# A change to a kernel

A Trainium2 kernel in raw Bass. Each change is traced through the code before it is run; then its result is given, and at the end why.

## The inputs

From the reference program:

~~~python
D_MODEL = 1024
BATCH = 1
SEQ = 2048
DEPTH = 1
CHUNK = 64
N_META = 16
HEAD_DIM = 64
N_Q_HEADS = 16
N_KV_HEADS = 2
Q_PER_KV = N_Q_HEADS // N_KV_HEADS
ATTN_WIDTH = N_Q_HEADS * HEAD_DIM
KV_WIDTH = N_KV_HEADS * HEAD_DIM
WINDOW = 128
WINDOW_CHUNKS = WINDOW // CHUNK
ROT_DIM = HEAD_DIM // 4
ROPE_THETA = 500000.0
POOL_WINDOWS = (2, 4, 8, 16)
N_POOL_GROUPS = len(POOL_WINDOWS)
POOL_WIDTH = D_MODEL
POOL_GROUP_DIM = POOL_WIDTH // N_POOL_GROUPS
MIX_WIDTH = ATTN_WIDTH + POOL_WIDTH
SPLIT_SIZES = (ATTN_WIDTH, KV_WIDTH, KV_WIDTH, ATTN_WIDTH, POOL_WIDTH, POOL_WIDTH)
IN_WIDTH = sum(SPLIT_SIZES)
SPLIT_POINTS = tuple(int(s) for s in np.cumsum(SPLIT_SIZES)[:-1])
EPS = 1e-6
NEG_INF = -1e30
kernel_name = "hymba_swa_sink_pool_hybrid"
_drawn_inputs = setup_inputs
def setup_inputs(seed: int = 0) -> dict:
    key = jax.random.key(seed)
    ks = jax.random.split(key, 9)
    f32 = jnp.float32
    x = jax.random.normal(ks[0], (BATCH, SEQ, D_MODEL), f32)
    meta_tokens = jax.random.normal(ks[1], (N_META, D_MODEL), f32)
    norm_gain = 1.0 + 0.02 * jax.random.normal(ks[2], (DEPTH, D_MODEL), f32)
    w_in = jax.random.normal(ks[3], (DEPTH, D_MODEL, IN_WIDTH), f32) * (D_MODEL ** -0.5)
    attn_sinks = jax.random.normal(ks[4], (DEPTH, N_Q_HEADS), f32)
    w_pool = jax.random.normal(ks[5], (DEPTH, N_POOL_GROUPS, POOL_GROUP_DIM, POOL_GROUP_DIM), f32) * (POOL_GROUP_DIM ** -0.5)
    pool_scale = 1.0 + 0.1 * jax.random.normal(ks[6], (DEPTH, POOL_WIDTH), f32)
    w_out = jax.random.normal(ks[7], (DEPTH, MIX_WIDTH, D_MODEL), f32) * (MIX_WIDTH ** -0.5)
    final_norm_gain = 1.0 + 0.02 * jax.random.normal(ks[8], (D_MODEL,), f32)
    return {"x": x, "meta_tokens": meta_tokens, "norm_gain": norm_gain, "w_in": w_in,
            "attn_sinks": attn_sinks, "w_pool": w_pool, "pool_scale": pool_scale,
            "w_out": w_out, "final_norm_gain": final_norm_gain}
def setup_inputs(seed=0):
    import zlib
    import numpy as np
    out = dict(_drawn_inputs(seed))
    spreads = {}
    factors = {'meta_tokens': 2.77, 'norm_gain': 5.472, 'attn_sinks': 8.0, 'final_norm_gain': 2.996}
    for name, (base, spread) in spreads.items():
        noise = np.random.default_rng([zlib.crc32(name.encode()), seed]).standard_normal(out[name].shape)
        drawn = base * np.exp(spread * noise) if base else spread * noise
        out[name] = jnp.asarray(drawn.astype(out[name].dtype))
    for name, factor in factors.items():
        out[name] = (out[name] * factor).astype(out[name].dtype)
    return out
~~~

## The kernel

This version passes the check below. Parts that the changes do not touch are left out, as marked.

~~~python
from contextlib import ExitStack
import numpy as np
import concourse.bass as bass
from concourse import mybir
F32 = mybir.dt.float32
F32R = mybir.dt.float32r
ACT = mybir.ActivationFunctionType
ALU = mybir.AluOpType
AXX = mybir.AxisListType.X
P = 128
D = 1024
KT = D // P
SEQ = 2048
META = 16
CH = 64
HD = 64
HALVES = 2
TOK = SEQ // HALVES
NTT = TOK // P
NCH = TOK // CH
TB = 512
NTB = TOK // TB
HT = 8
PT = 8
NG = 4
KEYS = META + 2 * CH
KPITCH = KEYS + META
# ... lines 28 to 34 stand in the diff
GROUP_BLOCKS = 6
B_BLOCKS = NG * GROUP_BLOCKS
C_STEPS = HT + PT
TG = 2
# ... lines 39 to 43 left out
def build(nc, x, meta, wa, wb, wp, wo, gain_n, gain_f, consts, ident_d, rot, rot_meta, out):
    ctx = ExitStack()
    with ctx:
# ... lines 47 to 49 left out
        def at(offset, name, shape, dt=F32):
            return nc.alloc_sbuf_tensor_at(name, shape, dt, offset=offset)
        def place(name, shape, dt=F32):
            size = 4 * int(np.prod(shape[1:]))
            offset = cursor[0]
            cursor[0] += (size + 31) // 32 * 32
            return at(offset, name, shape, dt), offset
        zh, zh_at = place("zh", [P, NTT, KT, P], F32R)
        zl, zl_at = place("zl", [P, NTT, KT, P], F32R)
        rows_in = [at(offset + 4 * TPG * D, name, [P, TPG, D]) for name, offset in (("rows0", zh_at), ("rows1", zl_at))]
        gates, g_at = place("gates", [P, HT, TOK])
# ... lines 61 to 63 left out
        qk, qk_at = place("qk", [P, NCH, 1 + HT, CH])
        gates = at(g_at, "gates_all", [P, HT + PT, TOK])
        wraw, _ = place("wraw", [P, 2, 1024])
        wsplit, _ = place("wsplit", [P, 2, 2, 1024], F32R)
        plh, pool_at = place("plh", [P, 2, TOK], F32R)
        pll, _ = place("pll", [P, 2, TOK], F32R)
# ... lines 70 to 74 left out
        r_at = cursor[0]
        pth, pth_at = place("pth", [P, 2, TB], F32R)
        ptl, _ = place("ptl", [P, 2, TB], F32R)
        probs = at(pth_at, "probs", [P, 4, 2 * KEYS])
# ... lines 79 to 88 stand in the diff
        assert cursor[0] <= r_at + 4 * 4096
        xr = at(r_at, "xr", [P, 4, D])
        cursor[0] = r_at + 4 * 4096
        ubuf, u_at = place("ubuf", [P, PRE + TOK])
        rotsrc = at(u_at, "rotsrc", [P, TOK])
        gsh = at(u_at, "gsh", [P, 2, TB], F32R)
        wsum, wsum_at = place("wsum", [P, META + TOK])
# ... lines 96 to 103 stand in the diff
        ident, _ = place("ident", [P, P])
        halo, _ = place("halo", [P, PT, META])
        zm, _ = place("zm", [P, KT, 2, META], F32R)
        cst, _ = place("cst", [P, 32])
        rotm, _ = place("rotm", [P, 2, META])
        stat, _ = place("stat", [P, 72])
        small, _ = place("small", [P, 16])
        assert cursor[0] <= 229344, cursor[0]
        sinks, pscale = cst[:, 10:18], cst[:, 18:26]
        wh, wl = wsplit[:, :, 0, :], wsplit[:, :, 1, :]
        mx, negm, sarg, esink = (stat[:, 8 * i:8 * i + 8] for i in range(4))
        den, dsum, rden, pgate = (stat[:, 8 * i:8 * i + 8] for i in range(4, 8))
# ... lines 116 to 119 left out
        ps = ctx.enter_context(nc.psum_tensor("ps", [P, 8, TB], F32))
        OB, SPARE, PB = 4, 5, (6, 7)
        def sem(name):
            return ctx.enter_context(nc.semaphore(name))
        ident_in = sem("ident_in")
        const_in = sem("const_in")
        meta_in = sem("meta_in")
        gn_first, gn_in = sem("gn_first"), sem("gn_in")
        gf_in = sem("gf_in")
        rot_tab = sem("rot_tab")
        x_first = [sem(f"x_first{i}") for i in range(4)]
        x_in = [sem(f"x_in{i}") for i in range(4)]
        res_in = sem("res_in")
        w_in = [sem(f"w_in{i}") for i in range(2)]
        out_last = sem("out_last")
        out_done = [sem(f"out_done{i}") for i in range(TG)]
        zm_step = sem("zm_step")
        z_ssq, z_std, z_rstd, z_norm, z_t, z_hi, z_lo = (sem("z_" + n) for n in ("ssq", "std", "rstd", "norm", "t", "hi", "lo"))
        w_hi, w_lo, c_used = sem("w_hi"), sem("w_lo"), sem("c_used")
        pb_done = [sem(f"pb_done{i}") for i in range(2)]
        pb_free = [sem(f"pb_free{i}") for i in range(2)]
        rot_in, rot_sw, rot_sin, rot_cos, rot_done = (sem("rot_" + n) for n in ("in", "sw", "sin", "cos", "done"))
        v_in, v_t, v_tok = sem("v_in"), sem("v_t"), sem("v_tok")
        vmm_r, vm_t, vm_hi, vm_done = sem("vmm_r"), sem("vm_t"), sem("vm_hi"), sem("vm_done")
        m_prod, m_sb, m_done, m_ev = sem("m_prod"), sem("m_sb"), sem("m_done"), sem("m_ev")
        km_sw, km_chain, km_done = sem("km_sw"), sem("km_chain"), sem("km_done")
        tanh_r = sem("tanh_r")
        s_done, s_mask, s_max, s_negm, s_sarg, s_exp = (sem("s_" + n) for n in ("done", "mask", "max", "negm", "sarg", "exp"))
# ... lines 148 to 154 stand in the diff
        c_done, h_add = sem("c_done"), sem("h_add")
        f_ssq, f_std, f_rstd, f_out = sem("f_ssq"), sem("f_std"), sem("f_rstd"), sem("f_out")
        zero_r = sem("zero_r")
        eps_r = sem("eps_r")
        psc_r = sem("psc_r")
# ... lines 160 to 164 left out
            return BLOCKS * h + A_TILES + B_BLOCKS + C_STEPS * tg + e
        def use_a(h, a):
            return USES * h + a
        def use_b(h, g, r):
            return USES * h + A_TILES + GROUP_BLOCKS * g + r
        LAST_BLOCK = BLOCKS * HALVES - 1
        CREDIT = 1
        def settle(eng):
            eng.wait_ge(const_in, 32)
        def z_bank(t):
            return PB[0] if t == 3 else 2 * (t % 3)
        def slot_free(eng, h, pos):
            if isinstance(pos, int) and pos == 2:
                eng.wait_ge(pb_done[0], USES * h + 2)
            elif not isinstance(pos, int) or pos > 2:
                eng.wait_ge(pb_done[1], USES * h + pos - 1)
            elif h > 0:
                slot_free_c(eng, h - 1, TG, pos)
        def slot_free_c(eng, h, tg, e):
            if not isinstance(e, int) or e >= 2:
                eng.wait_ge(c_used, (TG * h + tg) * (C_STEPS - 1) + e - 1)
            elif tg == 0:
                eng.wait_ge(pb_done[1], USES * (h + 1) + e - 1)
            elif e == 0:
# ... lines 189 to 196 left out
        def _(sp):
# ... lines 198 to 224 left out
            for t in range(TPG):
                sp.wait_ge(f_out, NTT * (HALVES - 1) + TPG + t + 1)
                sp.dma_start(out[HALVES - 1, TPG + t], rows[1][:, t, :]).then_inc(out_last, 16)
            sp.wait_ge(out_last, 16 * TPG)
# ... lines 229 to 240 stand in the diff
                gp.dma_start(cos_t[:, :], rot[h, 0]).then_inc(rot_tab, 16)
                gp.dma_start(sin_t[:, :], rot[h, 1]).then_inc(rot_tab, 16)
            def store_rows(h, tg):
                with pool.Fori(0, TPG) as t:
                    pool.wait_ge(f_out, NTT * h + TPG * tg + t + 1)
                    gp.dma_start(out[h, TPG * tg + t], rows[tg][:, t, :]).then_inc(out_done[tg], 16)
            for h in range(HALVES):
                for t in range(4, NTT):
                    pool.wait_ge(z_t, NTT * h + t - 4 + 1)
                    gp.dma_start(xr[:, t - 4, :], x[h, t]).then_inc(x_in[t - 4], 16)
# ... lines 251 to 255 left out
                def times_cos(r):
                    settle(pool)
                    pool.wait_ge(rot_sw, r + 1)
                    gp.tensor_tensor(rotsrc[:, :], rotsrc[:, :], cos_t[:, :], ALU.mult).then_inc(rot_cos, 1)
                times_cos((1 + HT) * h)
                if h == 0:
                    pool.wait_ge(km_sw, 1)
                    gp.tensor_tensor(km[:, :], km[:, :], rotm[:, 0, :], ALU.mult).then_inc(km_chain, 1)
                    gp.tensor_tensor(kms[:, :], kms[:, :], rotm[:, 1, :], ALU.mult).then_inc(km_chain, 1)
                    pool.wait_ge(km_chain, 2)
                    gp.tensor_tensor(km[:, :], km[:, :], kms[:, :], ALU.add).then_inc(km_chain, 1)
# ... lines 267 to 279 stand in the diff
                    last.then_inc(vmm_r, 1)
                if h > 0:
                    store_rows(h - 1, TG - 1)
                with pool.Fori(0, HT) as j:
                    times_cos((1 + HT) * h + 1 + j)
                pool.wait_ge(rot_done, (1 + HT) * (h + 1))
                gp.memset(ubuf[:, 0:PRE - META], 0.0).then_inc(u_halo, 1)
                with pool.Fori(0, NCH // 2) as pair:
# ... lines 288 to 309 stand in the diff
                pool.wait_ge(vw_lo, NCH * (h + 1))
                pool.wait_ge(pb_done[1], USES * (h + 1))
                pool.wait_ge(o_done, NCH * (h + 1) + CREDIT)
                gp.dma_start(gainf[:, :], gain_f).then_inc(gf_in, 16)
                if h + 1 < HALVES:
                    gp.dma_start(gainn[:, :], gain_n).then_inc(gn_in, 16)
                    load_tables(h + 1)
                for tg in range(TG):
                    for t in range(TPG):
                        pool.wait_ge(c_used, (TG * h + tg) * (C_STEPS - 1) + 3 * t + 1)
                        gp.dma_start(rows_in[tg][:, t, :], x[h, TPG * tg + t]).then_inc(res_in, 16)
                        if tg == 0 and h + 1 < HALVES:
                            pool.wait_ge(c_used, (TG * h + tg) * (C_STEPS - 1) + 3 * t + 2)
                            gp.dma_start(xr[:, t, :], x[h + 1, t]).then_inc(x_in[t], 16)
                        if tg == 1:
                            pool.wait_ge(f_out, NTT * h + t + 1)
                            gp.dma_start(out[h, t], rows[0][:, t, :]).then_inc(out_done[0], 16)
                pool.wait_ge(c_used, (TG * h + 1) * (C_STEPS - 1) + HT + 1)
                gp.dma_start(gainf1[:, :], gain_f).then_inc(gf_in, 16)
# ... lines 329 to 331 left out
        def _(act):
            sc = nc.scalar
            def split_hi(h, pos, slot, size=1024):
# ... lines 335 to 341 left out
                sc.activation(wh[:, slot, 0:size], wraw[:, slot, 0:size], ACT.Copy).then_inc(w_hi, 1)
            def square(src, junk, acc):
                return sc.activation(junk, src, ACT.Square, scale=1.0 / 32.0, accum_out=acc)
            def z_head(h, t):
# ... lines 346 to 351 left out
                sc.activation(std[:, t % 4:t % 4 + 1], ssq[:, t % 4:t % 4 + 1], ACT.Sqrt, bias=epst).then_inc(z_std, 1)
            def z_tail(h, t):
                act.wait_ge(z_t, NTT * h + t + 1)
                sc.activation(zh[:, t, :, :].rearrange("p k t -> p (k t)"),
                              ps[:, z_bank(t):z_bank(t) + 2, :].rearrange("p b n -> p (b n)"), ACT.Copy).then_inc(z_hi, 1)
            def final_stats(h, t, spill=junk[:, :]):
# ... lines 358 to 361 left out
                sc.activation(f_sd[:, t % 4:t % 4 + 1], f_ss[:, t % 4:t % 4 + 1], ACT.Sqrt, bias=epst).then_inc(f_std, 1)
            def copy_meta(count):
                act.wait_ge(m_prod, count + 1)
                sc.activation(mprod[0:2 * META, :], ps[0:2 * META, SPARE, 0:2 * P], ACT.Copy).then_inc(m_sb, 1)
            for h in range(HALVES):
# ... lines 367 to 388 left out
                def copy_v(h, tb):
                    act.wait_ge(pb_done[1], use_a(h, 0) + tb + 1)
                    sc.activation(wsum[:, tb * TB:tb * TB + TB], ps[:, PB[1], :], ACT.Copy).then_inc(v_in, 1)
                def copy_k(h, tb):
                    act.wait_ge(pb_done[0], use_a(h, 0) + tb + 1)
                    sc.activation(rotsrc[:, tb * TB:tb * TB + TB], ps[:, (0, PB[0])[tb], :], ACT.Copy).then_inc(rot_in, 1)
# ... lines 395 to 400 left out
                if h == 0:
# ... lines 402 to 404 left out
                    sc.activation(f_sd[0:META, 0:1], f_ss[0:META, 0:1], ACT.Sqrt, bias=epst[0:META]).then_inc(zm_step, 1)
# ... lines 406 to 410 left out
                if h == 0:
                    act.wait_ge(zm_step, 5)
                    sc.activation(zm[:, :, 0, :], ps[:, SPARE, 0:KT * META].rearrange("p (k t) -> p k t", t=META), ACT.Copy).then_inc(zm_step, 1)
# ... lines 414 to 425 left out
                sc.activation(vtok[:, :, :].rearrange("p m f -> p (m f)"), ps[:, 0:2, :].rearrange("p b n -> p (b n)"), ACT.Copy).then_inc(v_tok, 1)
                if h == 0:
                    act.wait_ge(vm_t, 1)
                    sc.activation(vmeta[0:32, :], ps[0:32, SPARE, 0:P], ACT.Copy)
                    sc.activation(vmeta[32:64, :], ps[0:32, SPARE, 0:P], ACT.Copy).then_inc(vm_hi, 1)
                def tanh(use, tb):
                    act.wait_ge(pb_done[tb], use + 1)
                    sc.activation(wsum[:, tb * TB:tb * TB + TB], ps[:, PB[tb], :], ACT.Tanh, scale=0.5).then_inc(tanh_r, 1)
# ... lines 434 to 438 left out
                        tanh(use_a(h, 3 + 2 * j), tb)
                with act.Fori(0, NG) as g:
                    for sub in range(4):
                        n = NCH * h + 4 * g + sub
                        split_hi(h, A_TILES + GROUP_BLOCKS * g + sub + 1, (sub + 1) % 2, size_b(sub + 1))
                        act.wait_ge(s_negm, n + 1)
                        for u in range(4):
                            for kv in range(2):
                                i = sc.activation(probs[:, u, kv * KEYS:kv * KEYS + KEYS], ps[:, u, kv * KEYS:kv * KEYS + KEYS], ACT.Exp,
                                                  bias=negm[:, 2 * u + kv:2 * u + kv + 1], scale=SCALE,
                                                  accum_out=den[:, 2 * u + kv:2 * u + kv + 1])
                            if u == 0:
                                act.wait_ge(s_sarg, n + 1)
                                sc.activation(esink, sarg, ACT.Exp)
                            elif u % 2 == 1:
                                i.then_inc(s_exp, 1)
                        if sub in (1, 2):
                            ut = PT * h + 2 * g + sub - 1
                            act.wait_ge(u_pool, ut + 1)
                            sc.activation(plh[:, sub - 1, :], wsum[:, META:META + TOK], ACT.Copy).then_inc(u_hi, 1)
                        def copy_out(tb):
                            if sub < 2:
# ... lines 461 to 463 left out
                                sc.activation(ubuf[:, PRE + tb * TB:PRE + tb * TB + TB], ps[:, PB[tb], :], ACT.Copy).then_inc(u_in, 1)
# ... lines 465 to 472 left out
                        lo_p, hi_p = slot * CH, slot * CH + CH
                        act.wait_ge(o_done, n + CREDIT)
                        sc.activation(vh[lo_p:hi_p, 0:4:3, :], vtok[lo_p:hi_p, 2 * g + sub // 2, :].rearrange("p (k d) -> p k d", k=2),
                                      ACT.Copy).then_inc(vw_hi, 1)
                        act.wait_ge(t_done, n + 1)
                        for kv in range(2):
                            sc.activation(pth[:, kv, :], ps[:, kv, :], ACT.Copy).then_inc(pt_hi, 1)
                        sc.activation(ptm[0:32, :], ps[0:32, 2, :], ACT.Copy).then_inc(pt_hi, 1)
                        sc.activation(ptm[64:96, :], ps[0:32, 2, :], ACT.Copy).then_inc(pt_hi, 1)
# ... lines 482 to 484 left out
                def gated_hi(tg, e, slot):
                    slot_free_c(act, h, tg, e)
                    sc.activation(gsh[:, slot, :], gates[:, e, tg * TB:tg * TB + TB], ACT.Copy).then_inc(gs_hi, 1)
                act.wait_ge(o_gate, NCH * h + NCH // TG + CREDIT)
                sc.activation(gsh[:, 0, :], gates[:, 0, 0:TB], ACT.Copy).then_inc(gs_hi, 1)
                act.wait_ge(o_gate, NCH * (h + 1) + CREDIT)
                act.wait_ge(pb_free[0], FREES * (h + 1) + CREDIT)
                act.wait_ge(pb_free[1], FREES * (h + 1) + CREDIT)
                for tg in range(TG):
# ... lines 494 to 498 left out
                    for e in range(peeled):
# ... lines 500 to 502 left out
                        elif tg > 0 and h + 1 < HALVES:
# ... lines 504 to 516 left out
        def _(dve):
# ... lines 518 to 556 left out
            for h in range(HALVES):
# ... lines 558 to 561 left out
                def swap(r):
# ... lines 563 to 566 left out
                    ve.tensor_tensor(swapped[:, :], swapped[:, :], sin_t[:, :], ALU.mult).then_inc(rot_sin, 1)
                def rotate(r, dst):
# ... lines 569 to 571 left out
                    ve.tensor_tensor(dst, rotsrc[:, :].rearrange("p (c t) -> p c t", t=CH),
                                     swapped[:, :].rearrange("p (c t) -> p c t", t=CH), ALU.add).then_inc(rot_done, 1)
                def meta_sum(dst, count):
                    dve.wait_ge(m_done, count + 1)
                    ve.tensor_reduce(dst, ps[:, SPARE, 2 * P:2 * P + 2 * META].rearrange("p (l t) -> p t l", l=2), AXX, ALU.add).then_inc(m_ev, 1)
                def silu(dst, use, count, tb):
                    dve.wait_ge(tanh_r, count)
                    ve.scalar_tensor_tensor(dst, wsum[:, tb * TB:tb * TB + TB], 1.0, ps[:, PB[tb], :], ALU.add, ALU.mult).then_inc(pb_free[tb], 1)
# ... lines 580 to 586 left out
                if h == 0:
# ... lines 588 to 590 left out
                    ve.scalar_tensor_tensor(meta_rows[:, :], meta_rows[:, :], f_rs[0:META, 0:1], gainn[0:META, :], ALU.mult, ALU.mult).then_inc(zm_step, 1)
                    dve.wait_ge(const_in, 32)
                    ve.tensor_scalar(pgate, pscale, 0.5, None, ALU.mult).then_inc(psc_r, 1)
                    ve.tensor_scalar(nsinks, sinks, -1.0, None, ALU.mult).then_inc(psc_r, 1)
                    dve.wait_ge(psc_r, 2)
                if h == 0:
                    dve.wait_ge(zm_step, 6)
                    ve.tensor_tensor(zm[:, :, 1, :], ps[:, SPARE, 0:KT * META].rearrange("p (k t) -> p k t", t=META), zm[:, :, 0, :].bitcast(F32), ALU.subtract).then_inc(zm_step, 1)
# ... lines 599 to 601 left out
                if h == 0:
                    meta_sum(km[:, :], 0)
                    dve.wait_ge(m_ev, 1)
                    ve.stream_shuffle(kms[:, :], km[:, :], SWAP).then_inc(km_sw, 1)
                rotate((1 + HT) * h, qk[:, :, 0, :])
# ... lines 607 to 611 left out
                if h == 0:
                    dve.wait_ge(vm_hi, 1)
                    ve.tensor_tensor(vmeta[64:96, :], ps[0:32, SPARE, 0:P], vmeta[0:32, :].bitcast(F32), ALU.subtract).then_inc(vm_done, 1)
                with dve.Fori(0, HT) as j:
# ... lines 616 to 618 left out
                    rotate((1 + HT) * h + 1 + j, qk[:, :, 1 + j, :])
                    if h > 0:
                        dve.wait_ge(out_done[1], 16 * TPG * h)
                    for tb in range(NTB):
                        silu(gates[:, j, tb * TB:tb * TB + TB], use_a(h, 3 + 2 * j), (2 * HT + 2 * PT) * h + 2 * j + tb + 1, tb)
                with dve.Fori(0, NG) as g:
                    for sub in range(4):
                        n = NCH * h + 4 * g + sub
                        scores = ps[:, 0:4, 0:2 * KEYS].rearrange("p u (k s) -> p u k s", k=2)
                        dve.wait_ge(s_done, n + 1 + CREDIT)
                        if h == 0 and sub == 0:
                            for kv in range(2):
                                empty = ps[:, 0:4, kv * KPITCH + CH:kv * KPITCH + 2 * CH]
                                i = ve.tensor_scalar(empty, empty, cst[:, bass.ds(6 + g, 1)], None, ALU.add)
                                i.then_inc(s_mask, 1)
                            dve.wait_ge(s_mask, 2 * (g + 1))
                        ve.tensor_reduce(mx, scores, AXX, ALU.max).then_inc(s_max, 1)
                        dve.wait_ge(s_max, n + 1)
                        ve.scalar_tensor_tensor(negm, mx, -SCALE, nsinks, ALU.mult, ALU.min).then_inc(s_negm, 1)
                        dve.wait_ge(s_negm, n + 1)
                        ve.tensor_tensor(sarg, negm, sinks, ALU.add).then_inc(s_sarg, 1)
                        if sub in (1, 2):
# ... lines 641 to 645 left out
                            ve.tensor_tensor_scan(wsum[:, :], ubuf[:, META:PRE + TOK], ubuf[:, bass.ds(META - (2 << g), META + TOK)], 0.0,
                                                  ALU.add, ALU.subtract).then_inc(u_sum, 1)
                            dve.wait_ge(u_sum, ut + 1)
                            ve.scalar_tensor_tensor(wsum[:, META:META + TOK], wsum[:, META:META + TOK], cst[:, bass.ds(2 + g, 1)],
                                                    ubuf[:, PRE:PRE + TOK], ALU.mult, ALU.subtract).then_inc(u_pool, 1)
                            if h == 0:
                                ve.tensor_copy(halo[:, 2 * g + sub - 1, :], ubuf[:, TOK + PRE - META:TOK + PRE]).then_inc(u_halo, 1)
                        if h > 0 and sub < 2:
                            dve.wait_ge(u_halo, 1 + PT + 1 + 2 * g + sub)
                            ve.tensor_copy(ubuf[:, PRE - META:PRE], halo[:, 2 * g + sub, :]).then_inc(u_halo, 1)
                        pr = probs[:, :, :].rearrange("p u (k s) -> p (u k) s", k=2)
                        for half in range(2):
                            heads = slice(4 * half, 4 * half + 4)
                            dve.wait_ge(s_exp, 2 * n + half + 1)
                            ve.tensor_tensor(dsum[:, heads], den[:, heads], esink[:, heads], ALU.add).then_inc(d_sum, 1)
                            dve.wait_ge(d_sum, 2 * n + half + 1)
                            ve.reciprocal(rden[:, heads], dsum[:, heads]).then_inc(d_rcp, 1)
                            dve.wait_ge(d_rcp, 2 * n + half + 1)
                            ve.tensor_tensor(pr[:, heads], pr[:, heads], rden[:, heads].unsqueeze(2).to_broadcast([P, 4, KEYS]), ALU.mult).then_inc(p_ready, 1)
                        if sub in (1, 2):
                            dve.wait_ge(u_hi, ut + 1)
                            ve.tensor_tensor(pll[:, sub - 1, :], wsum[:, META:META + TOK], plh[:, sub - 1, :].bitcast(F32), ALU.subtract).then_inc(u_lo, 1)
                        split_lo(block_b(h, g, sub + 1), (sub + 1) % 2, size_b(sub + 1))
                        def gate_tile(tb):
                            if sub >= 2:
                                silu(gates[:, HT + 2 * g + sub - 2, tb * TB:tb * TB + TB], None,
# ... lines 672 to 674 left out
                        lo_p, hi_p = slot * CH, slot * CH + CH
                        dve.wait_ge(vw_hi, n + 1)
                        ve.tensor_tensor(vl[lo_p:hi_p, 0:4:3, :], vtok[lo_p:hi_p, 2 * g + sub // 2, :].rearrange("p (k d) -> p k d", k=2),
                                         vh[lo_p:hi_p, 0:4:3, :].bitcast(F32), ALU.subtract).then_inc(vw_lo, 1)
                        if h == 0 and sub < 2:
                            meta_sum(ubuf[:, PRE - META:PRE], 2 + 2 * g + sub)
                        for kv in range(2):
                            dve.wait_ge(pt_hi, 4 * n + kv + 1)
                            ve.tensor_tensor(ptl[:, kv, :], ps[:, kv, :], pth[:, kv, :].bitcast(F32), ALU.subtract)
                        dve.wait_ge(pt_hi, 4 * n + 4)
                        ve.tensor_tensor(ptm[32:64, :], ps[0:32, 2, :], ptm[0:32, :].bitcast(F32), ALU.subtract).then_inc(pt_lo, 1)
                        gate_tile(1)
                        dve.wait_ge(o_done, n + 1 + CREDIT)
                        gslice = gates[:, 0:HT, bass.ds((4 * g + sub) * CH, CH)]
                        ve.scalar_tensor_tensor(gslice, ps[:, OB, :].rearrange("p (j t) -> p j t", t=CH), 0.5, gslice, ALU.mult, ALU.mult).then_inc(o_gate, 1)
                    split_lo(block_b(h, g, 5), 1, SMALL)
                    for dt in range(2):
                        if dt == 1:
                            split_lo(block_b(h, g, 6), 0)
                        for tb in range(NTB):
                            dve.wait_ge(pb_done[tb], use_b(h, g, 4 + dt) + 1)
                            gt = gates[:, HT + 2 * g + dt, tb * TB:tb * TB + TB]
                            ve.scalar_tensor_tensor(gt, ps[:, PB[tb], :], stat[:, bass.ds(56 + 2 * g + dt, 1)], gt, ALU.mult, ALU.mult).then_inc(pb_free[tb], 1)
                def gated_lo(tg, e, slot):
                    b = C_BLOCKS * h + C_STEPS * tg + e
                    dve.wait_ge(gs_hi, b + 1)
                    ve.tensor_tensor(gsl[:, slot, :], gates[:, e, tg * TB:tg * TB + TB], gsh[:, slot, :].bitcast(F32), ALU.subtract).then_inc(gs_lo, 1)
# ... lines 702 to 735 left out
        def _(pe):
            te = nc.tensor
            def rhs_z(z, tb, k):
                return z[:, tb * (TB // P):(tb + 1) * (TB // P), k, :]
            def project_k0():
                pe.wait_ge(w_hi, block_a(h, 0) + 1)
                for pair in range(2):
                    cols = slice(2 * P * pair, 2 * P * (pair + 1))
                    pe.wait_ge(z_hi, NTT * h + 2 * pair + 2)
                    for k in range(KT):
                        te.matmul(ps[:, 0, cols], wh[:, 0, k * P:k * P + P], zh[:, 2 * pair:2 * pair + 2, k, :], start=pair == 0 and k == 0, stop=False)
                pe.wait_ge(w_lo, block_a(h, 0) + 1)
                for k in range(KT):
                    te.matmul(ps[:, 0, :], wl[:, 0, k * P:k * P + P], rhs_z(zh, 0, k), start=False, stop=False)
                pe.wait_ge(z_lo, NTT * h + 4)
                for k in range(KT):
                    last = te.matmul(ps[:, 0, :], wh[:, 0, k * P:k * P + P], rhs_z(zl, 0, k), start=False, stop=k == KT - 1)
                last.then_inc(pb_done[0], 1)
            def project(slot, tb, k0, k1, bank=None):
                bank = tb if bank is None else bank
                for k in range(k0, k1):
                    w_h, w_l = wh[:, slot, k * P:k * P + P], wl[:, slot, k * P:k * P + P]
                    te.matmul(ps[:, PB[bank], :], w_h, rhs_z(zh, tb, k), start=k == 0, stop=False)
                    te.matmul(ps[:, PB[bank], :], w_h, rhs_z(zl, tb, k), start=False, stop=False)
                    last = te.matmul(ps[:, PB[bank], :], w_l, rhs_z(zh, tb, k), start=False, stop=k == KT - 1)
                if k1 == KT:
                    last.then_inc(pb_done[bank], 1)
                return last
            def project_meta(slot):
                for k in range(KT):
                    last = te.matmul(ps[0:2 * META, SPARE, 0:2 * P], zm[:, k, :, :].rearrange("p l t -> p (l t)"),
                                     wsplit[:, slot, :, k * P:k * P + P], start=k == 0, stop=k == KT - 1)
                last.then_inc(m_prod, 1)
            def turn_meta(count):
                pe.wait_ge(m_sb, count + 1)
                for l in range(2):
                    last = te.matmul(ps[:, SPARE, 2 * P:2 * P + 2 * META], mprod[0:2 * META, l * P:l * P + P],
                                     ident[0:2 * META, 0:2 * META], start=l == 0, stop=l == 1)
                last.then_inc(m_done, 1)
            def z_transpose(h, t):
# ... lines 776 to 778 left out
                elif t > 3:
                    pe.wait_ge(z_lo, NTT * h + t - 2)
                elif h > 0:
                    pe.wait_ge(h_add, NTT * h - TPG + t + 1)
                for k in range(KT):
                    last = te.transpose(ps[:, z_bank(t) + k // 4, (k % 4) * P:(k % 4) * P + P], xr[:, t % 4, k * P:k * P + P], ident[:, :])
                last.then_inc(z_t, 1)
# ... lines 786 to 792 stand in the diff
                    z_transpose(h, t)
                if h > 0:
                    pe.wait_ge(h_add, NTT * h)
                def tile_a(a, slot, bank_free):
# ... lines 797 to 810 left out
                if h == 0:
                    pe.wait_ge(zm_step, 4)
                    for k in range(KT):
                        last = te.transpose(ps[:, SPARE, k * META:k * META + META], meta_rows[:, k * P:k * P + P], ident[0:META, 0:META])
                    last.then_inc(zm_step, 1)
# ... lines 816 to 834 left out
                for m in range(NTT):
                    last = te.transpose(ps[:, m // 4, (m % 4) * P:(m % 4) * P + P], wsum[:, m * P:m * P + P], ident[:, :])
                last.then_inc(v_t, 1)
                if h == 0:
                    pe.wait_ge(vmm_r, 1)
                    te.transpose(ps[0:32, SPARE, 0:P], vmm[:, :], ident[:, :]).then_inc(vm_t, 1)
# ... lines 841 to 844 left out
                with pe.Fori(1, HT) as j:
                    tile_a(2 + 2 * j, 0, lambda tb: pe.wait_ge(pb_free[tb], FREES * h + j + CREDIT))
                    gate_tile(j)
                if h == 0:
                    pe.wait_ge(km_done, 1)
                    pe.wait_ge(vm_done, 1)
                with pe.Fori(0, NG) as g:
                    for sub in range(4):
# ... lines 853 to 865 stand in the diff
                        def bank_free(tb):
                            if sub in (1, 2):
                                pe.wait_ge(u_in, 2 * (ut - 1) + tb + 1)
                            else:
                                pe.wait_ge(pb_free[tb], FREES * h + HT + 4 * g + sub // 3 + CREDIT)
                        bank_free(0)
                        project(slot, 0, 0, KT)
                        if h == 0 and sub < 2:
                            pe.wait_ge(m_ev, 2 + 2 * g + sub)
                            project_meta(slot)
                        bank_free(1)
                        project(slot, 1, 0, SOFTMAX_STEPS)
                        for u in range(4):
                            if u % 2 == 0:
                                pe.wait_ge(p_ready, 2 * n + u // 2 + 1)
                            for kv in range(2):
                                te.transpose(ps[:, kv, u * P:u * P + P], probs[:, u, kv * KPITCH:kv * KPITCH + 2 * CH], ident[:, :])
                        for u in range(4):
                            last = te.transpose(ps[0:32, 2, u * P:u * P + P], probs[:, u, META0:KPITCH], ident[:, :])
                        last.then_inc(t_done, 1)
                        if h == 0 and sub < 2:
                            turn_meta(2 + 2 * g + sub)
# ... lines 888 to 890 left out
                        pe.wait_ge(o_gate, n + CREDIT)
                        ob = ps[:, OB, :]
                        for kv in range(2):
                            v_h = vh[:, 2 * kv:2 * kv + 2, :].rearrange("p a d -> p (a d)")
                            v_l = vl[:, 2 * kv:2 * kv + 2, :].rearrange("p a d -> p (a d)")
                            te.matmul(ob, v_h, pth[:, kv, :], start=kv == 0, stop=False)
                            te.matmul(ob, v_h, ptl[:, kv, :], start=False, stop=False)
                            te.matmul(ob, v_l, pth[:, kv, :], start=False, stop=False)
                        te.matmul(ob, vmeta[0:96, :], ptm[0:96, :], start=False, stop=True).then_inc(o_done, 1)
                    for dt in range(2):
                        pe.wait_ge(w_lo, block_b(h, g, 4 + dt) + 1)
                        pe.wait_ge(u_lo, PT * h + 2 * g + 2)
                        for tb in range(NTB):
                            pe.wait_ge(pb_free[tb], FREES * h + HT + 4 * g + 2 + dt + CREDIT)
                            mo = ps[:, PB[tb], :]
                            for ct in range(2):
                                m_h, m_l = wh[:, dt, ct * P:ct * P + P], wl[:, dt, ct * P:ct * P + P]
                                te.matmul(mo, m_h, plh[:, ct, tb * TB:tb * TB + TB], start=ct == 0, stop=False)
                                te.matmul(mo, m_h, pll[:, ct, tb * TB:tb * TB + TB], start=False, stop=False)
                                last = te.matmul(mo, m_l, plh[:, ct, tb * TB:tb * TB + TB], start=False, stop=ct == 1)
                            last.then_inc(pb_done[tb], 1)
                for tg in range(TG):
                    def step(e, slot, first=False, final=False, ts=range(TPG)):
# ... lines 914 to 918 left out
                        for t in ts:
                            if first and tg > 0:
                                pe.wait_ge(h_add, NTT * h + (tg - 1) * TPG + t + 1)
                            elif first and t == OB // 2:
                                pe.wait_ge(o_gate, NCH * (h + 1) + CREDIT)
                            elif first and t == PB[0] // 2:
                                for tb in range(NTB):
                                    pe.wait_ge(pb_free[tb], FREES * (h + 1) + CREDIT)
                            g_h, g_l = gsh[:, slot, t * P:t * P + P], gsl[:, slot, t * P:t * P + P]
                            for dh in range(2):
                                w_h, w_l = wh[:, slot, dh * TB:dh * TB + TB], wl[:, slot, dh * TB:dh * TB + TB]
                                co = ps[:, 2 * t + dh, :]
                                te.matmul(co, g_h, w_h, start=first, stop=False)
                                te.matmul(co, g_h, w_l, start=False, stop=False)
                                last = te.matmul(co, g_l, w_h, start=False, stop=final)
                            if final:
                                last.then_inc(c_done, 1)
                        if not final:
                            last.then_inc(c_used, 1)
# ... lines 938 to 949 left out
_INS = ["x", "meta", "wa", "wb", "wp", "wo", "gain_n", "gain_f", "consts", "ident", "rot", "rot_meta"]
def rotary_tables():
    half = HD // 4 // 2
    inv = (np.float32(500000.0) ** (-np.arange(half, dtype=np.float32) * np.float32(2.0 / (HD // 4)))).astype(np.float32)
    ang = np.arange(META + SEQ, dtype=np.float32)[None, :] * inv[:, None]
    cos, sin = np.cos(ang).astype(np.float32), np.sin(ang).astype(np.float32)
    c = np.ones((HD, META + SEQ), np.float32)
    s = np.zeros((HD, META + SEQ), np.float32)
    c[0:half], c[half:2 * half] = cos, cos
    s[0:half], s[half:2 * half] = -sin, sin
    return np.concatenate([c, c]), np.concatenate([s, s])
def kernel(x, meta_tokens, norm_gain, w_in, attn_sinks, w_pool, pool_scale, w_out, final_norm_gain):
# ... lines 962 to 964 left out
    pairs = [np.r_[j * HD:(j + 1) * HD, (HT + j) * HD:(HT + j + 1) * HD] for j in range(HT)]
# ... lines 966 to 983 left out
    consts = np.zeros((P, 32), np.float32)
    consts[:HD, 0] = 1.0
    consts[HD:, 1] = 1.0
    consts[:, 2:6] = [0.5, 0.25, 0.125, 0.0625]
    consts[:, 6] = -1e30
    sinks = np.asarray(attn_sinks)[0]
    for u in range(4):
        for kv in range(2):
            for i in range(2):
                consts[i * CH:(i + 1) * CH, 10 + 2 * u + kv] = sinks[kv * 8 + 2 * u + i]
    consts[:, 18:26] = np.asarray(pool_scale)[0].reshape(PT, P).T
    cos, sin = rotary_tables()
    rot = np.stack([np.stack([t[:, META + h * TOK:META + (h + 1) * TOK] for t in (cos, sin)]) for h in range(HALVES)])
    rot_meta = np.stack([cos[:, :META], sin[:, :META]], axis=1)
    arrays = {
        "x": np.asarray(x)[0].reshape(HALVES, NTT, P, D),
# ... lines 1000 to 1003 left out
        "consts": consts, "ident": np.eye(P, dtype=np.float32), "rot": rot, "rot_meta": rot_meta,
# ... lines 1005 to 1007 left out
    for name in _INS:
        a = np.ascontiguousarray(arrays[name])
        ins[f"in_{name}"] = a
        args.append(nc.dram_tensor(f"in_{name}", a.shape, mybir.dt.from_np(a.dtype), kind="ExternalInput").ap())
# ... lines 1012 to 1015 left out
~~~

## The check

Each version is built for the chip and then run in the instruction-level simulator with its race detector on. The run must end, and the outputs must be finite and agree with the reference within bounds. A version can fail by a data race, a semaphore race, a deadlock, NaN or inf, wrong values, a read of memory that it has not written, or a refusal by the build. The simulator fills memory that was never written with NaN and refuses most reads of bytes that still belong to an earlier tile.

## Change 1, to the kernel above

~~~diff
--- before.py
+++ after.py
@@ -28,7 +28,7 @@
 META0 = 2 * CH
 EPS = 1e-6
 SOFTMAX_STEPS = 3
-WARM = 20
+WARM = 36
 SCALE = HD ** -0.5
 PRE = 32
 A_TILES = 2 + 2 * HT
@@ -79,10 +79,8 @@
         ptm, _ = place("ptm", [P, TB], F32R)
         qh, _ = place("qh", [P, HT * CH], F32R)
         ql, _ = place("ql", [P, HT * CH], F32R)
-        kmask, _ = place("kmask", [P, 2, CH])
         km, _ = place("km", [P, META])
         kms, _ = place("kms", [P, META])
-        kmm, _ = place("kmm", [P, 2, META])
         vm, _ = place("vm", [P, META])
         vmm, _ = place("vmm", [P, 2 * META])
         mprod, _ = place("mprod", [P, 2 * P])
@@ -96,8 +94,8 @@
         gsl = at(wsum_at, "gsl", [P, 2, TB], F32R)
         vtok, vtok_at = place("vtok", [P, NTT, P])
         gainf = at(vtok_at, "gainf", [P, D])
-        kh, _ = place("kh", [P, 2, KPITCH], F32R)
-        kl, _ = place("kl", [P, 2, KPITCH], F32R)
+        kh, _ = place("kh", [P, KPITCH], F32R)
+        kl, _ = place("kl", [P, KPITCH], F32R)
         vh, _ = place("vh", [P, 4, HD], F32R)
         vl, _ = place("vl", [P, 4, HD], F32R)
         vmeta, _ = place("vmeta", [P, P], F32R)
@@ -148,7 +146,7 @@
         d_sum, d_rcp, p_ready, t_done = sem("d_sum"), sem("d_rcp"), sem("p_ready"), sem("t_done")
         pt_hi, pt_lo = sem("pt_hi"), sem("pt_lo")
         o_done, o_gate = sem("o_done"), sem("o_gate")
-        qs_hi, qs_lo, ks_m, ks_hi, qs_ready = sem("qs_hi"), sem("qs_lo"), sem("ks_m"), sem("ks_hi"), sem("qs_ready")
+        qs_hi, qs_lo, ks_hi, qs_ready = sem("qs_hi"), sem("qs_lo"), sem("ks_hi"), sem("qs_ready")
         vw_hi, vw_lo = sem("vw_hi"), sem("vw_lo")
         u_in, u_sum, u_pool, u_hi, u_lo, u_halo = (sem("u_" + n) for n in ("in", "sum", "pool", "hi", "lo", "halo"))
         gs_hi, gs_lo, gs_first = sem("gs_hi"), sem("gs_lo"), sem("gs_first")
@@ -229,12 +227,12 @@
         @block.gpsimd
         def _(pool):
             gp = nc.gpsimd
-            gp.memset(kh[:, :, :].bitcast(F32), 0.0).then_inc(zero_r, 1)
+            gp.memset(kh[:, :].bitcast(F32), 0.0).then_inc(zero_r, 1)
             gp.dma_start(ident[:, :], ident_d).then_inc(ident_in, 16)
             gp.dma_start(cst[:, :], consts).then_inc(const_in, 16)
             gp.dma_start(rotm[:, :, :], rot_meta).then_inc(const_in, 16)
             gp.dma_start(meta_rows[:, :], meta).then_inc(meta_in, 16)
-            gp.memset(kl[:, :, :].bitcast(F32), 0.0).then_inc(s_done, CREDIT)
+            gp.memset(kl[:, :].bitcast(F32), 0.0).then_inc(s_done, CREDIT)
             gp.memset(vh[:, :, :].bitcast(F32), 0.0).then_inc(o_gate, CREDIT)
             gp.memset(vl[:, :, :].bitcast(F32), 0.0).then_inc(o_done, CREDIT)
             def load_tables(h):
@@ -267,13 +265,13 @@
                     pool.wait_ge(km_chain, 3)
                     pool.wait_ge(zero_r, 1)
                     pool.wait_ge(s_done, 1)
-                    for kv in range(2):
-                        gp.tensor_tensor(kmm[:, kv, :], km[:, :], cst[:, kv:kv + 1].to_broadcast([P, META]), ALU.mult).then_inc(km_chain, 1)
+                    ends = [slice(0, META), slice(KPITCH - META, KPITCH)]
+                    for end in ends:
+                        gp.tensor_copy(kh[:, end], km[:, :]).then_inc(km_chain, 1)
                     pool.wait_ge(km_chain, 5)
-                    gp.tensor_copy(kh[:, 0, META0:KPITCH].rearrange("p (k t) -> p k t", t=META), kmm[:, :, :]).then_inc(km_chain, 1)
-                    pool.wait_ge(km_chain, 6)
-                    gp.tensor_tensor(kl[:, 0, META0:KPITCH].rearrange("p (k t) -> p k t", t=META), kmm[:, :, :],
-                                     kh[:, 0, META0:KPITCH].bitcast(F32).rearrange("p (k t) -> p k t", t=META), ALU.subtract).then_inc(km_done, 1)
+                    for end in ends:
+                        last = gp.tensor_tensor(kl[:, end], km[:, :], kh[:, end].bitcast(F32), ALU.subtract)
+                    last.then_inc(km_done, 1)
                     pool.wait_ge(m_ev, 2)
                     for kv in range(2):
                         last = gp.tensor_tensor(vmm[:, META * kv:META * kv + META], vm[:, :], cst[:, kv:kv + 1].to_broadcast([P, META]), ALU.mult)
@@ -288,22 +286,18 @@
                     for slot in range(2):
                         n = NCH * h + 2 * pair + slot
                         c = 2 * pair + slot
-                        keys = slice(CH * slot, CH * slot + CH)
+                        keys = slice(META + CH * slot, META + CH * slot + CH)
                         settle(pool)
                         pool.wait_ge(s_done, n + CREDIT)
-                        gp.tensor_tensor(kmask[:, :, :], qk[:, c, 0:1, :].to_broadcast([P, 2, CH]),
-                                         cst[:, 0:2].unsqueeze(2).to_broadcast([P, 2, CH]), ALU.mult).then_inc(ks_m, 1)
+                        gp.tensor_copy(kh[:, keys], qk[:, c, 0, :]).then_inc(ks_hi, 1)
                         gp.tensor_copy(qh[:, :].rearrange("p (j t) -> p j t", t=CH), qk[:, c, 1:1 + HT, :]).then_inc(qs_hi, 1)
-                        settle(pool)
-                        pool.wait_ge(ks_m, n + 1)
-                        gp.tensor_copy(kh[:, :, keys], kmask[:, :, :]).then_inc(ks_hi, 1)
                         settle(pool)
                         pool.wait_ge(qs_hi, n + 1)
                         gp.tensor_tensor(ql[:, :].rearrange("p (j t) -> p j t", t=CH), qk[:, c, 1:1 + HT, :],
                                          qh[:, :].bitcast(F32).rearrange("p (j t) -> p j t", t=CH), ALU.subtract).then_inc(qs_lo, 1)
                         settle(pool)
                         pool.wait_ge(ks_hi, n + 1)
-                        gp.tensor_tensor(kl[:, :, keys], kmask[:, :, :], kh[:, :, keys].bitcast(F32), ALU.subtract).then_inc(qs_ready, 1)
+                        gp.tensor_tensor(kl[:, keys], qk[:, c, 0, :], kh[:, keys].bitcast(F32), ALU.subtract).then_inc(qs_ready, 1)
                 pool.wait_ge(pb_free[1], FREES * (h + 1) - 2 + CREDIT)
                 pool.wait_ge(gs_hi, C_BLOCKS * h + 1)
                 gp.tensor_tensor(gsl[:, 0, :], gates[:, 0, 0:TB], gsh[:, 0, :].bitcast(F32), ALU.subtract).then_inc(gs_first, 1)
@@ -786,7 +780,7 @@
             pe.wait_ge(zero_r, 1)
             with pe.Fori(0, WARM // 4):
                 for _ in range(4):
-                    te.matmul(ps[:, SPARE, 0:2 * KEYS], kh[:, 0, 0:P], kh[:, :, :].rearrange("p k s -> p (k s)")[:, 0:2 * KEYS], start=True, stop=True)
+                    te.matmul(ps[:, SPARE, 0:KPITCH], kh[:, 0:P], kh[:, :], start=True, stop=True)
             pe.wait_ge(ident_in, 16)
             for h in range(HALVES):
                 for t in range(4):
@@ -853,13 +847,19 @@
                         n = NCH * h + 4 * g + sub
                         slot = sub % 2
                         pe.wait_ge(qs_ready, n + 1)
-                        for u in range(4):
-                            q_h, q_l = qh[:, u * P:u * P + P], ql[:, u * P:u * P + P]
-                            so = ps[:, u, 0:2 * KEYS]
-                            k_h, k_l = (w[:, :, :].rearrange("p k s -> p (k s)")[:, 0:2 * KEYS] for w in (kh, kl))
-                            te.matmul(so, q_h, k_h, start=True, stop=False)
-                            te.matmul(so, q_h, k_l, start=False, stop=False)
-                            last = te.matmul(so, q_l, k_h, start=False, stop=True)
+                        for i in range(4):
+                            pair = []
+                            for kv, u in ((0, i), (1, (i + 2) % 4)):
+                                rows_kv = slice(kv * HD, kv * HD + HD)
+                                window = slice(META * (1 - kv), META * (1 - kv) + KEYS)
+                                pair.append((ps[:, u, kv * KEYS:kv * KEYS + KEYS], *(m[rows_kv, u * P:u * P + P] for m in (qh, ql)),
+                                             *(m[rows_kv, window] for m in (kh, kl))))
+                            for so, q_h, q_l, k_h, k_l in pair:
+                                te.matmul(so, q_h, k_h, start=True, stop=False)
+                            for so, q_h, q_l, k_h, k_l in pair:
+                                te.matmul(so, q_h, k_l, start=False, stop=False)
+                            for so, q_h, q_l, k_h, k_l in pair:
+                                last = te.matmul(so, q_l, k_h, start=False, stop=True)
                         last.then_inc(s_done, 1)
                         pe.wait_ge(w_lo, block_b(h, g, sub) + 1)
                         ut = PT * h + 2 * g + sub
~~~

### Trace

1. The hunks in order.
- WARM goes from 20 to 36, so the warm-up loop makes 9 trips of 4 matmuls.
- SBUF: `kmask` (512 B) and `kmm` (128 B) go. `km`, `kms`, `vm`, `vmm`, `mprod` slide down.
- `kh`, `kl` shrink from `[P, 2, KPITCH]` to `[P, KPITCH]`, 160 columns each.
- Semaphore `ks_m` goes.
- Pool's zeroing memsets of `kh`, `kl` are reindexed.
- Pool's meta keys are copied into both ends of `kh`, `kl`; `km_chain` now tops out at 5.
- Pool's per-chunk keys go to columns META+CH*slot straight from `qk`.
- PE warm-up writes SPARE columns 0:160.
- PE scores use 64-row operands, two per step, in banks 0 to 3.

2. Score layout. META=16, CH=64, KEYS=144, KPITCH=160. Before, flat columns 0:128 were kv0 keys, 128:144 kv0 meta, 144:160 kv1 meta, 160:288 kv1 keys. Does the new window reproduce this? `kh` now holds meta 0:16, slot 0 at 16:80, slot 1 at 80:144, meta 144:160. For kv=0 the window is 16:160, giving keys then meta in PSUM columns 0:144. For kv=1 it is 0:144, giving meta then keys in 144:288. So kv1 meta lands at 144:160 and its keys at 160:288, identical to the old order. The mask `kv * KPITCH + CH` hits 64:128 and 224:288, both slot 1. The transposes at `kv * KPITCH` and `META0:KPITCH` still match, as do the `Exp` slices `kv * KEYS`.

3. Partitions. `pairs` puts head j in rows 0:64 and head HT+j in rows 64:128; consts columns 0 and 1 marked kv0 as the first HD rows and kv1 as the rest. `rows_kv` takes 0:64 and 64:128 of q and k alike. The formerly masked half contributed products with zero, so the sums are unchanged. Stationary is 64 rows by 128 columns, moving 64 by 144; both start at partition 0 or 64, the row positions the Trainium skill's TensorE page allows. Output is fp32, 288 columns in a 512-column bank.

4. Written-bits. Each bank now receives two groups, each opened by `start=True`, which clears the whole bank's bits. Could one group wipe another that is still open? The trips are:
- i=0: kv0 bank 0, kv1 bank 2.
- i=1: kv0 bank 1, kv1 bank 3.
- i=2: kv0 bank 2, kv1 bank 0.
- i=3: kv0 bank 3, kv1 bank 1.

Within a trip the two groups have different banks; bank 0's kv0 group has issued its third matmul before kv1 opens it at i=2. The PSUM page says clearing touches bits, not data, and that matmuls land in program order. The first half keeps its finished sums.

5. Row tiles in one bank. The PSUM page states that different row tiles may not write one bank at the same time. Bank 2 is last written by row tile 64 at i=0 (sixth matmul) and first by row tile 0 at i=2 (thirteenth). Could these overlap? Between them stand six matmuls in banks 1 and 3, three per row tile. Matmuls start and end in program order, and the twelfth, on row tile 64, must follow the eighth and tenth on the same rows, themselves after the sixth. The thirteenth starts no earlier than the twelfth. That keeps the two writes apart; the (i+2)%4 pairing gives the same distance for banks 0, 1 and 3.

6. `last.then_inc(s_done, 1)` sits on the i=3, kv1 matmul. Does it cover the kv0 matmul beside it? The TensorE page gives in-order completion even for concurrent tiles, so one increment on the last suffices. The count stays one per chunk; DVE's `s_done, n + 1 + CREDIT` is met as before.

7. Pool meta chain. `km_chain` takes 2 from the products, 1 from the add, then 2 copies: 5, and `pool.wait_ge(km_chain, 5)` matches. The old level 6 has no printed waiter. Both `kl` subtractions run, only the second increments `km_done`. Does this leave the first open? The GPSIMD queue is strict FIFO per Q7 core, and the increment needs every core done with the second, so each is done with the first. Zeroing precedes: `zero_r` 1 covers `kh`, `s_done` 1 covers `kl`.

8. Warm-up reads of all of `kh` versus Pool's meta copies: the copies wait for `km_chain` 3, which descends from `km_sw`, then DVE's `meta_sum`, then `m_done` on a later PE matmul. The warm-up matmuls complete before that. They wait for `zero_r` and write 160 columns of one bank.

9. Chunk loop. At n=0 the `kh` copy waits `s_done` 1 (the memset credit), at n=1 level 2, at n=31 level 32: scores n-1 are finished, so overwriting `kh`, `qh`, `ql`, `kl` is closed. The removed `ks_m` wait guarded only `kmask`. `ks_hi` reaches n+1 once per chunk, and the subtraction waits for it. `qs_hi` still guards `qh` before `ql`. The `ql` subtraction precedes the `kl` one on Pool, and `qs_ready` rides on the latter. Columns 16:144 do not touch the meta ends.

10. The `kl` subtraction now reads `qk` late, and `gates_all` may overlay `qk` (the bytes placed by lines 61 to 63 are left out). Could DVE's silu tile overwrite a chunk first? If adjacent, chunks are 2304 B and pool tiles 4096 B. At g=0, sub=2, tile 0 covers chunks 0 and 1; at sub=3, tile 1 ends at byte 8192, within chunk 3. DVE reaches there only after `s_done` for that chunk, hence after PE's `qs_ready, n + 1`, carried by the newest reader. Group 3's last tile ends at 32768, below chunk 15's end at 36864. Ordered.

11. Space. `pth`, `ptl`, `ptm`, `qh`, `ql` total 14336 B, so `km` starts there; the region ends at 14336+64+64+64+128+1024=15680, under 16384. Old and new places lie in `xr[:, 3]` alike, whose loads are ordered per whole tile. `kh` and `kl` save 640 B each, so nothing outgrows 229344.

12. First and later reads. At n=0 slot 1 is zero from the memset and is masked by -1e30. At n=1 both slots hold keys. At n=16 slot 1 still holds chunk 15 of the first half, as the window needs. All 288 score columns are written before DVE's reduce, so no NaN is met.

13. Weighing. No shape, count or order failed. The riskiest new access is two row tiles sharing banks 0 to 3, closed by `((0, i), (1, (i + 2) % 4))`, which separates them by six matmuls. The remaining uncertainty is the omitted lines and how row-tiled float32r operands are judged. The forecast is that the version passes.

Verdict before the run: it passes the check (chance of passing: 87 in 100).

### Result

The version failed with a data race.

~~~text
PsumBankConflict: PSUM bank conflict (core 0): PE WRITE(ps) and the earlier PE WRITE(ps) both use PSUM bank 2, partitions 0-31, and nothing orders them: the earlier instruction is PE instruction #1015 and engine PE is only synchronized with PE instructions through #961. PSUM collision: two Tensor Engine matmuls from different row tiles (stationary operands at SBUF partitions 64 and 0, tiling mode 64x128) write the same PSUM bank quadrant (partitions 0-127 and 0-127) without ordering. The PE array runs different row tiles of one tiling mode concurrently; on trn2 this is NRT error 1004 (PSUM_COLLISION) at 4 or more fp32 columns per matmul and silently wrong sums at 1-2 columns.
Prior Instruction I-3666 :  PE Matmult out=[dt.float32@ps_set+1168:[[4096, 128], [1, 144]]] in=[dt.float32r@kh_87_set+10240:[[160, 64], [1, 144]], dt.float32r@ql_73_set+33024:[[512, 64], [1, 128]]] start_tensor_calc=False stop_tensor_calc=True tile_size=(64, 128) tile_position=(64, 0) 
Current Instruction I-3673 :  PE Matmult out=[dt.float32@ps_set+1024:[[4096, 128], [1, 144]]] in=[dt.float32r@kh_87_set+16:[[160, 64], [1, 144]], dt.float32r@qh_72_set+256:[[512, 64], [1, 128]]] start_tensor_calc=True stop_tensor_calc=False tile_size=(64, 128) tile_position=(0, 0) 
~~~

## Trying a fix

The message puts two writes in bank 2. The prior one, I-3666 at ps+1168 (1024 + 144), is the sixth matmul of the scores: `i=0`, kv1, `q_l`, row tile 64. The current one, I-3673 at ps+1024, is the thirteenth: `i=2`, kv0, `q_h`, row tile 0. No wait stands in `for i in range(4)`, so `last.then_inc(s_done, 1)` comes too late. Step 5 met this hazard but took queue order and six intervening matmuls for synchronisation. The line `for kv, u in ((0, i), (1, (i + 2) % 4))` makes every bank change row tile after the second trip, so banks 0, 1 and 3 have the same fault. The repair can supply a completion wait between trips 1 and 2; one there covers all four banks and keeps each pair concurrent.

~~~diff
--- before.py
+++ after.py
@@ -148,4 +148,5 @@
         o_done, o_gate = sem("o_done"), sem("o_gate")
         qs_hi, qs_lo, ks_hi, qs_ready = sem("qs_hi"), sem("qs_lo"), sem("ks_hi"), sem("qs_ready")
+        s_half = sem("s_half")
         vw_hi, vw_lo = sem("vw_hi"), sem("vw_lo")
         u_in, u_sum, u_pool, u_hi, u_lo, u_halo = (sem("u_" + n) for n in ("in", "sum", "pool", "hi", "lo", "halo"))
@@ -849,4 +850,6 @@
                         pe.wait_ge(qs_ready, n + 1)
                         for i in range(4):
+                            if i == 2:
+                                pe.wait_ge(s_half, n + 1)
                             pair = []
                             for kv, u in ((0, i), (1, (i + 2) % 4)):
@@ -861,4 +864,6 @@
                             for so, q_h, q_l, k_h, k_l in pair:
                                 last = te.matmul(so, q_l, k_h, start=False, stop=True)
+                            if i == 1:
+                                last.then_inc(s_half, 1)
                         last.then_inc(s_done, 1)
                         pe.wait_ge(w_lo, block_b(h, g, sub) + 1)
~~~

The last matmul of trip 1 completes after all twelve of the first two trips, so the wait at trip 2 orders both uses of each bank. `s_half` rises once per chunk, to `n + 1`, and its next increment follows the wait on PE: no deadlock and no counting race. It replaces `ks_m`, so the semaphore total is that of the passing kernel. Later chunks are ordered through `p_ready`. What remains is a fault past the first chunk that this one hid, perhaps in the new `qk` reads. Chance of passing: 88 in 100.

The patched version passed the check.

The run confirms that a completion wait between the second and third trips satisfies the check in banks 0 to 3; the patched version was not run on a chip. It cures the fault and keeps the two-row-tile scores and the smaller `kh` and `kl`. It gives up the overlap of the third trip with the end of the second: PE also waits for trip 1, although trip 2 reuses only the banks of trip 0.

## Why change 1 failed

The deciding rule is in the Trainium skill's PSUM page: different row tiles may not access one bank at the same time, and software must synchronise them. Disjoint columns do not help. Before the change the score operands covered all 128 partitions, so no second row tile existed.

The change was not run on a chip. Concurrent writes of this width would raise error 1004; the run shows only that nothing orders the two writes, not that they would meet after six matmuls.

The trace in hindsight. Step 5 found the exact pair, then closed it with "That keeps the two writes apart". It cited in-order start and end, and took distance for order. The TensorE page pairs that in-order behaviour with concurrent tiles, and back-to-back matmuls overlap their drains. The printed score loop has its last wait, `pe.wait_ge(qs_ready, n + 1)`, before all 24 matmuls, so nothing synchronised PE with its own sixth one; the patched version adds that wait through `s_half`.

Step 5 also miscounted "the same distance". Banks 2 and 3 have six matmuls between their row tiles; banks 0 and 1 have eight (fifth to fourteenth in bank 0). Step 13 repeated six for all and named this access as the riskiest, then called it closed.

To carry over. Matmuls issued in between are not an ordering the check accepts.
